# A change to a kernel

A Trainium2 kernel in raw Bass. Each change is traced through the code before it is run; then its result is given, and at the end why.

## The inputs

From the reference program:

~~~python
D_MODEL = 1024
BATCH = 1
SEQ = 512
DEPTH = 2
CTX_LEN = 256
GRID_W = 64
N_EVEN = (DEPTH + 1) // 2
N_ODD = DEPTH // 2
EPS = 1e-6
N_MOD = 6
D_FF = 4 * D_MODEL
C_HYENA = D_MODEL // 2
HYENA_ORDER = 2
HYENA_SHORT_W = 3
N_BANDS = 16
FILTER_EMB = 1 + 2 * N_BANDS
FILTER_HIDDEN = 64
DECAY_MIN = math.log(100.0) / 1.5
DECAY_MAX = math.log(100.0) / 0.3
DIFF_HEAD_DIM = 64
DIFF_V_DIM = 2 * DIFF_HEAD_DIM
DIFF_HEADS = (D_MODEL // 2) // DIFF_V_DIM
C_DIFF = DIFF_HEADS * DIFF_V_DIM
QK_WIDTH = DIFF_HEADS * 2 * DIFF_HEAD_DIM
HY_WIDTH = 3 * C_HYENA
D_EVEN_IN = HY_WIDTH + 2 * QK_WIDTH + C_DIFF
EVEN_SPLITS = (HY_WIDTH, HY_WIDTH + QK_WIDTH, HY_WIDTH + 2 * QK_WIDTH)
KV_START = HY_WIDTH + QK_WIDTH
ROPE_AXIS = DIFF_HEAD_DIM // 2
ROPE_BASE = 10000.0
Q_BLOCK = 128
D_RNN = 1280
RG_BLOCKS = 16
RG_BS = D_RNN // RG_BLOCKS
RG_CONV_W = 4
RG_CONV_LEFT = 2
RG_C = 8.0
kernel_name = 'hybrid_hyena_diffattn_rglru_dit'
~~~

The reference program's inputs, by name, type and shape:

~~~text
x: float32 [1, 512, 1024]
c: float32 [1, 1024]
ctx: float32 [1, 256, 1024]
c_ctx: float32 [1024]
ada_w: float32 [2, 1024, 6144]
ada_b: float32 [2, 6144]
norm1_g: float32 [2, 1024]
norm2_g: float32 [2, 1024]
mlp_w1: float32 [2, 1024, 4096]
mlp_w2: float32 [2, 4096, 1024]
final_g: float32 [1024]
ev_w_in: float32 [1, 1024, 3072]
ev_w_out: float32 [1, 1024, 1024]
hy_short_w: float32 [1, 3, 1536]
hy_short_b: float32 [1, 1536]
hy_f_w1: float32 [1, 33, 64]
hy_f_b1: float32 [1, 64]
hy_f_w2: float32 [1, 64, 64]
hy_f_b2: float32 [1, 64]
hy_f_w3: float32 [1, 64, 2048]
hy_f_b3: float32 [1, 2048]
hy_f_freq: float32 [1, 64]
hy_f_decay: float32 [1, 2, 2, 512]
hy_bias: float32 [1, 2, 512]
df_lq1: float32 [1, 64]
df_lk1: float32 [1, 64]
df_lq2: float32 [1, 64]
df_lk2: float32 [1, 64]
df_subln_g: float32 [1, 128]
od_w_in: float32 [1, 1024, 2560]
od_w_out: float32 [1, 1280, 1024]
rg_conv_w: float32 [1, 4, 1280]
rg_conv_b: float32 [1, 1280]
rg_wa: float32 [1, 2, 16, 80, 80]
rg_ba: float32 [1, 2, 1280]
rg_wx: float32 [1, 2, 16, 80, 80]
rg_bx: float32 [1, 2, 1280]
rg_lam: float32 [1, 2, 1280]
~~~

## The kernel

This version passes the check below. Parts that the changes do not touch are left out, as marked.

~~~python
import math
from contextlib import ExitStack
import numpy as np
import concourse.bass as bass
from concourse import mybir
F32 = mybir.dt.float32
F32R = mybir.dt.float32r
ALU = mybir.AluOpType
ACT = mybir.ActivationFunctionType
AX = mybir.AxisListType
P = 128
D = 1024
KT = D // P
LAT, CTX = 512, 256
TOK = LAT + CTX
TT = TOK // P
LT, CT = LAT // P, CTX // P
EPS = 1e-6
CH = 512
CHT = CH // P
HEADS = 4
HD = 64
DFF = 4096
DR = 1280
RT = DR // P
RB = 80
NCHUNK = 4
WCOLS = 256
RING = 4
LAM_INIT = 0.8 - 0.6 * math.exp(-0.3 * 0)
ADA_BLOCKS = 6 * D // WCOLS
# ... lines 32 to 40 left out
U_EVIN = 0
U_EVOUT = U_EVIN + 24
U_MLP0 = U_EVOUT + 8
U_ODIN = U_MLP0 + 64
U_ODOUT = U_ODIN + 20
U_MLP1 = U_ODOUT + 8
ADA_PER_CHUNK = ADA_BLOCKS // NCHUNK
ADA_LOAD = (1, 4, 6, 8, 12, 14)
ADA_AFTER = (1, 3, 5, 9, 11, 13)
TILES = {}
# ... lines 51 to 54 left out
    TILES[_name] = len(_order)
# ... lines 56 to 58 left out
    TILES[_name] = len(_order)
# ... lines 60 to 71 left out
FREED = []
# ... lines 73 to 82 left out
COL = {}
# ... lines 84 to 88 left out
CHUNK_T = 5
RECTS = []
PAIRS = []
# ... lines 92 to 101 left out
NP_ = len(PAIRS)
GATE_TILES = [(ch, d, m) for ch in range(2) for d in range(2) for m in range(CHUNK_T)]
# ... lines 104 to 133 left out
def backbone(nc, A, out):
    C = {n: A[n] for n in A if n.startswith("k_")}
    with ExitStack() as ctx:
        def sb(name, shape, at=ctx, dt=F32):
            return at.enter_context(nc.sbuf_tensor(name, shape, dt))
        def sem(name):
            return ctx.enter_context(nc.semaphore(name))
        XT = sb("XT", [P, KT, TOK])
        ring = sb("ring", [P, RING, KT * WCOLS])
        ident = sb("ident", [P, P])
        ones = sb("ones", [P, P])
# ... lines 145 to 148 left out
        rs = sb("rs", [P, TOK])
        tmpA = sb("tmpA", [P, 2, TOK])
        tmpB = sb("tmpB", [P, 2, TOK])
# ... lines 152 to 155 left out
        M = ctx.enter_context(nc.psum_tensor("M", [P, 4, 512], F32))
        Mf = M[:, :, :].rearrange("p a b -> p (a b)")
        with ExitStack() as s:
# ... lines 159 to 170 left out
            decay = sb("decay", [P, 2048], s)
            hyb = sb("hyb", [1, 1024], s)
# ... lines 173 to 179 stand in the diff
            with ExitStack() as s2:
                xin = sb("xin", [P, TT, D], s2)
            with ExitStack() as s2:
                hsum = sb("hsum", [P, TT, CH], s2)
                hdif = sb("hdif", [P, TT, CH], s2)
        with ExitStack() as s:
            vt = sb("vt", [P, TT, CH], s)
            qk = sb("qk", [P, 8, TOK], s)
            V = sb("V", [P, TT, CH], s)
            with ExitStack() as s2:
                xn = sb("xn", [P, 2, KT, TOK], s2, F32R)
# ... lines 191 to 195 left out
            with ExitStack() as s2:
                osb = sb("osb", [P, HEADS, TOK], s2)
                E = sb("E", [P, 4, TOK], s2)
                Am = sb("Am", [P, 2, TOK], s2)
                aT = sb("aT", [P, TT, TOK], s2)
                mx = sb("mx", [P, 48], s2)
# ... lines 202 to 207 stand in the diff
            con_ctx = sb("con_ctx", [P, 2, CT, CTX], s)
            KR = 2
# ... lines 210 to 213 left out
            Z = sb("Z", [P, 4, TOK], s)
            sb("keep_stats", [P, 4 * 48], s)
            x12 = sb("x12", [P, 8, TOK], s)
        with ExitStack() as s:
            mixr = sb("mixr", [P, 2, KT, TOK], s, F32R)
            sb("keep_osb2", [P, HEADS, TOK], s)
            ws_o = sb("ws_o", [P, 2, 2, KT * P], s, F32R)
        with ExitStack() as s:
            xm = sb("xm", [P, 2, KT, TOK], s, F32R)
            hT = sb("hT", [P, 2, 8, TOK], s, F32R)
            ws_m = sb("ws_m", [P, 2, 2, KT * P], s, F32R)
            araw = sb("araw", [P, KT * WCOLS], s)
            aacc1 = sb("aacc1", [P, 2, WCOLS], s)
        with ExitStack() as s:
            gel = sb("gel", [P, RT, LAT], s)
            xc = sb("xc", [P, RT, TOK], s)
            with ExitStack() as s2:
                xo = sb("xo", [P, 2, KT, TOK], s2, F32R)
                ws_d = sb("ws_d", [P, 2, 2, KT * P], s2, F32R)
# ... lines 233 to 240 left out
        with ExitStack() as s:
            sb("keep_gel", [P, RT, LAT], s)
            gelr = sb("gelr", [P, 2, RT, LAT], s, F32R)
            ws_g = sb("ws_g", [P, 2, 2, RT * P], s, F32R)
        with ExitStack() as s:
            xf = sb("xf", [P, KT, LAT], s)
# ... lines 247 to 260 left out
        wgd = nc.dram_tensor("wgd", (2, P, 2, 2, NP_, P), F32, kind="Internal").ap()
        x12d = nc.dram_tensor("x12d", (8, P, TOK), F32, kind="Internal").ap()
        w_in = [sem(f"w_in{i}") for i in range(RING)]
        wh_ready = sem("wh_ready")
        wl_ready = sem("wl_ready")
        ada_used = [sem("ada_used_dve"), sem("ada_used_pe")]
# ... lines 267 to 271 left out
        ada1_summed = sem("ada1_summed")
        y_full = sem("y_full")
# ... lines 274 to 279 stand in the diff
        h2_ready = sem("h2_ready")
        mix_hi = sem("mix_hi")
        mix_lo = sem("mix_lo")
        ss_copied = sem("ss_copied")
        acc_full = sem("acc_full")
        acc_free = {"a": sem("acc_free_act"), "d": sem("acc_free_dve")}
# ... lines 286 to 297 left out
        mod_ready = sem("mod_ready")
        hid_mm = sem("hid_mm")
        hid_arg = sem("hid_arg")
        hid_act = sem("hid_act")
# ... lines 302 to 306 left out
        kst_ready = sem("kst_ready")
        kst_out = [sem(f"kst_out{i}") for i in range(KS)]
        sq_ready = sem("sq_ready")
        ss_full = sem("ss_full")
        ms_ready = sem("ms_ready")
        rms_ready = sem("rms_ready")
# ... lines 313 to 319 left out
        rope_done = sem("rope_done")
# ... lines 321 to 344 left out
        wg_zero = sem("wg_zero")
        wg_built = sem("wg_built")
# ... lines 347 to 354 left out
        hh_ready = sem("hh_ready")
# ... lines 356 to 360 left out
        ada_steps = sem("ada_steps")
        dve_chain = sem("dve_chain")
        ot_sent = [sem(f"ot_sent{i}") for i in range(2)]
        def col(name, m=0):
            i, at, _ = COL[name]
            return cols[:, i, at + m:at + m + 1]
# ... lines 367 to 372 stand in the diff
        @block.sync
        def _(sp):
            def load_block(b, src, i=None, per=0):
                old = b - RING
                if old >= B_EVIN:
                    need = LAST_UNIT[old] + 1
                    sp.wait_ge(wl_ready, need if i is None else i * per + need)
                elif old >= 0:
                    sp.wait_ge(ada_used[old % 2], old // 2 + 1)
                _, kt, n = src.shape
                dst = ring[:, b % RING, 0:kt * n].rearrange("p (k n) -> p k n", k=kt)
# ... lines 384 to 441 left out
            def mlp_stream(b0, layer):
# ... lines 443 to 447 left out
                with sp.Fori(0, NCHUNK) as i:
                    for j in range(4):
                        load_block(b0 + j, w1c[bass.ds(i * 4 + j, 1)].rearrange("c p k n -> p (c k) n"), i, 16)
                    for j in range(4):
                        src = w2c[bass.ds(i, 1)].rearrange("c p k n -> p (c k) n")[:, :, j * WCOLS:(j + 1) * WCOLS]
# ... lines 453 to 470 left out
        def _(pe):
            def claim(n, i=None, per=0):
                if n >= 2:
                    by, k = FREED[n - 2]
                    pe.wait_ge(acc_free[by], k if i is None else i * per + k)
            def arrived(b):
                pe.wait_ge(w_in[b % RING], 16 * (b // RING + 1))
            def split(u, i=None, per=0):
                pe.wait_ge(wl_ready, u + 1 if i is None else i * per + u + 1)
            def project(n, u, rhs, kt=KT, both=True, ready=None):
                s = n % 2
# ... lines 482 to 488 stand in the diff
                                             start=(k == 0 and x == 0), stop=(k == kt - 1 and x == 2))
                return last
# ... lines 491 to 497 left out
            for k in range(KT):
                claim(k)
# ... lines 500 to 505 stand in the diff
                last = pe.matmul(Mf[0:64, a:z], fw1[:, :], feats[:, a:z], start=True, stop=True)
            last.then_inc(hid_mm, 1)
            pe.wait_ge(hid_act, 1)
# ... lines 509 to 511 left out
            def ada_columns(j, src, i=None):
                for m in range(2):
                    for c in range(2):
                        at = 4 * j + 2 * m + c
                        if i is not None:
                            at = i * (4 * ADA_PER_CHUNK) + at
# ... lines 518 to 520 left out
            def ada_pair(x):
# ... lines 522 to 528 left out
                last.then_inc(ada_used[1], 1)
            def ada_finish(x):
                pe.wait_ge(arow_ready, x + 1)
                for m in range(2):
                    at = 4 * (2 * x + 1) + 2 * m
                    last = pe.transpose(M[:, 3, at:at + 2], arow[0:2, m * P:(m + 1) * P], ident[0:2, 0:2])
                last.then_inc(arow_turned, 1)
# ... lines 536 to 541 stand in the diff
            for o in range(2):
                for t in range(TT):
# ... lines 544 to 546 left out
                    for f in range(2):
                        c0 = (2 * o + f) * CH
# ... lines 549 to 552 left out
                for tab, nt, t0 in ((fil_lat, LT, 0), (fil_ctx, CT, LT)):
                    for m in range(nt):
                        for part, src in ((0, hsum), (1, hdif)):
                            claim(kn)
                            for t in range(nt):
                                last = pe.matmul(acc[:, kn % 2, 0:CH], tab[:, part, t, m * P:(m + 1) * P],
                                                 src[:, t0 + t, :], start=(t == 0), stop=(t == nt - 1))
                            last.then_inc(acc_full, 1)
                            if part == 0:
                                ada_pair((kn - TILES["khat"]) // 2)
# ... lines 563 to 576 stand in the diff
                        pe.wait_ge(vt_ready, n0 + t - 1)
                    for c in range(CHT):
                        last = pe.transpose(M[:, t % 2, c * P:(c + 1) * P], src[:, c, t * P:(t + 1) * P], ident[:, :])
                    last.then_inc(vt_full, 1)
            def swapped(j):
                pe.wait_ge(qk_ready, j + 1)
                if j >= 2:
                    pe.wait_ge(rope_done, j - 1)
                pe.matmul(M[:, j % 2, :], swap[:, :], qk[:, j, 0:LAT], start=True, stop=True).then_inc(swap_full, 1)
            for j in range(24):
# ... lines 587 to 593 stand in the diff
                    to_time_major(stg, 0)
                if j == 9:
                    pe.wait_ge(acc_free["a"], FREED[TILES["v"] + 3][1])
# ... lines 597 to 654 left out
            for o in range(2):
# ... lines 656 to 667 left out
                for c in range(CHT):
# ... lines 669 to 676 left out
                    last.then_inc(acc_full, 1)
                if o == 0:
                    pe.wait_ge(acc_free["d"], FREED[TILES["inv0"] + 3][1])
                    to_time_major(Z, 2 * TT)
            for j in range(KT):
# ... lines 682 to 688 stand in the diff
                ada = 0
                with pe.Fori(0, NCHUNK) as i:
# ... lines 691 to 714 stand in the diff
            for ch in range(2):
                pe.wait_ge(ld_wg, 16 * (ch + 1))
                for d in range(2):
                    for m in range(CHUNK_T):
                        mine = [p for p, (c, _) in enumerate(PAIRS) if c == m]
                        for g in range(2):
# ... lines 721 to 726 left out
                            last.then_inc(acc_full, 1)
                            n += 1
            for j in range(KT):
# ... lines 730 to 741 stand in the diff
                claim(n)
                for k in range(KT):
                    last = pe.transpose(acc[:, n % 2, k * P:(k + 1) * P], xf[:, k, t * P:(t + 1) * P], ident[:, :])
                last.then_inc(acc_full, 1)
        @block.scalar
        def _(act):
            chain = [0]
            def link(ins):
                chain[0] += 1
                ins.then_inc(act_chain, 1)
                act.wait_ge(act_chain, chain[0])
            def full(n, i=None, per=0):
                act.wait_ge(acc_full, n + 1 if i is None else i * per + n + 1)
# ... lines 755 to 757 left out
            for k in range(KT):
                full(k)
                act.activation(XT[:, k, :], acc[:, k % 2, 0:TOK], ACT.Copy).then_inc(acc_free["a"], 1)
            for i in range(2):
# ... lines 762 to 767 stand in the diff
            act.activation(lams[:, 0:2], lams[:, 0:2], ACT.Exp).then_inc(lam_exp, 1)
            def hi_unit(u, i=None, per=0):
                b, raw = unit_raw(u)
                w = unit_ws(u)
                kt = RT if w is ws_g else KT
                k = 16 * (b // RING + 1)
                act.wait_ge(w_in[b % RING], k if i is None else i * 32 + k)
# ... lines 775 to 780 left out
            for o in range(2):
# ... lines 782 to 788 left out
                for m in range(12):
# ... lines 790 to 793 left out
                    act.activation(kst[:, kn % KS, :], acc[:, n % 2, 0:CH], ACT.Copy,
                                   scale=1.0 / (LAT if m < 8 else CTX)).then_inc(kst_ready, 1)
                    act.wait_ge(kst_ready, kn + 1)
                    act.sem_inc(acc_free["a"], 1)
                    if m % 2 == 0:
                        x = kn // 2
                        act.wait_ge(ada_used[1], x + 1)
                        if x >= 1:
# ... lines 802 to 818 stand in the diff
                        act.activation(dst[:, k, 0:w], tmpA[:, k % 2, 0:w], ACT.Copy, scale=col("final", k)
                                       ).then_inc(hi_ready, 1)
                        continue
                    for c, a, z in lat_ctx(both):
                        last = act.activation(dst[:, 0, k, a:z], tmpA[:, k % 2, a:z], ACT.Identity,
                                              scale=sc_n[:, layer, which, k, c:c + 1],
                                              bias=mods[:, layer, shift + k, c:c + 1])
                    last.then_inc(hi_ready, 1)
            for i in range(KS):
                act.wait_ge(kst_out[i], 16 * (24 // KS))
            act.wait_ge(h_sumdif, 2 * TT)
            act.wait_ge(mod_ready, 1)
# ... lines 831 to 837 stand in the diff
                    act.activation(dst[:, t, :], M[:, t % 2, :], ACT.Copy).then_inc(vt_ready, 1)
            for j in range(24):
                n = TILES["hyv"] + j
# ... lines 841 to 908 left out
            def mlp(n0, r0, both):
                w = TOK if both else LAT
                u0 = U_MLP0 if both else U_MLP1
                with act.Fori(0, NCHUNK) as i:
                    hi_unit(u0, i)
                    hi_unit(u0 + 1, i)
                    for j in range(8):
                        full(n0 + j, i, 16)
                        if j >= 2:
                            act.wait_ge(h2_ready, i * 8 + r0 + j - 1)
                        act.activation(tmpA[:, j % 2, 0:w], acc[:, (n0 + j) % 2, 0:w], ACT.Relu).then_inc(rl_ready, 1)
                        act.wait_ge(rl_ready, i * 8 + r0 + j + 1)
                        act.sem_inc(acc_free["a"], 1)
                        act.activation(hT[:, 0, j, 0:w], tmpA[:, j % 2, 0:w], ACT.Square).then_inc(h_ready, 1)
# ... lines 923 to 936 stand in the diff
                if j < RT:
                    act.activation(gel[:, j, :], acc[:, n % 2, 0:LAT], ACT.Gelu_apprx_tanh
                                   ).then_inc(acc_free["a"], 1)
                else:
                    act.activation(xc[:, j - RT, :], acc[:, n % 2, 0:TOK], ACT.Identity,
                                   scale=col("conv_w", RT + j), bias=col("conv_b", j - RT)).then_inc(u_mid, 1)
# ... lines 943 to 945 left out
            for group in GROUPS:
                for ch, d, m in group:
                    x = GATE_TILES.index((ch, d, m))
                    v = d * RT + CHUNK_T * ch + m
                    if x >= CHUNK_T:
                        act.wait_ge(hh_ready, x - CHUNK_T + 1)
                    for dst, bias in ((Rg, 0), (Ig, 1)):
                        full(n)
# ... lines 954 to 963 stand in the diff
                    if x >= 2:
                        act.wait_ge(bsq_ready, x - 1)
# ... lines 966 to 969 left out
                for ch, d, m in group:
                    x = GATE_TILES.index((ch, d, m))
                    act.wait_ge(bsq_ready, x + 1)
# ... lines 973 to 989 stand in the diff
                if t >= 2:
                    act.wait_ge(ot_sent[t % 2], 16 * (t // 2))
                act.activation(ot[:, t % 2, :], acc[:, n % 2, :], ACT.Copy).then_inc(out_ready, 1)
                act.wait_ge(out_ready, t + 1)
                act.sem_inc(acc_free["a"], 1)
        @block.vector
        def _(dve):
            chain = [0]
            def link(ins):
                chain[0] += 1
                ins.then_inc(dve_chain, 1)
                dve.wait_ge(dve_chain, chain[0])
            def full(n, i=None, per=0):
                dve.wait_ge(acc_full, n + 1 if i is None else i * per + n + 1)
# ... lines 1004 to 1006 left out
            for i in range(3):
                n = sum(x[1] for x in ROWS[i])
# ... lines 1009 to 1014 stand in the diff
            C3 = float(np.float32(2 * math.pi - C1 - C2))
            PI = float(np.nextafter(np.float32(math.pi), np.float32(0)))
            dve.wait_ge(ld_fil, 16 * 13)
# ... lines 1018 to 1023 stand in the diff
                link(dve.tensor_scalar(kk, kk, MAGIC, None, ALU.subtract))
# ... lines 1025 to 1030 stand in the diff
            link(dve.tensor_scalar(spl[:, 2, :], spl[:, 1, :], 2.0, None, ALU.add))
            link(dve.reciprocal(spl[:, 3, :], spl[:, 2, :]))
            link(dve.tensor_tensor(spl[:, 1, :], spl[:, 1, :], spl[:, 3, :], ALU.mult))
# ... lines 1034 to 1055 left out
            def modulation(l):
                src = M[:, 3, 0:96].rearrange("p (m c) -> p m c", c=2)
# ... lines 1058 to 1065 left out
            def ada_products(w, dst, step, then):
                for k in range(KT):
                    for c in range(2):
                        src = w[:, k * WCOLS:(k + 1) * WCOLS]
# ... lines 1070 to 1078 left out
            for o in range(2):
# ... lines 1080 to 1096 left out
                for x in range(o * TT, (o + 1) * TT):
                    b = 2 * x
                    dve.wait_ge(w_in[b % RING], 16 * (b // RING + 1))
                    if x >= 1:
                        dve.wait_ge(ada_full, x)
# ... lines 1102 to 1126 stand in the diff
                    dve.wait_ge(xr_ready, i * KT + k + 1)
                    for c, a, z in lat_ctx(both):
                        last = dve.tensor_scalar(tmpB[:, k % 2, a:z], tmpA[:, k % 2, a:z],
# ... lines 1130 to 1139 stand in the diff
                todo = [(tap, a, z) for _, a, z in lat_ctx(True) for tap in range(width) if tap != left]
                for x, (tap, a, z) in enumerate(todo):
# ... lines 1142 to 1151 left out
                taps(TILES["hyv"] + j, stg[:, j % 4, :], tap + 1, "short_w", 12, tap, 1, 3)
# ... lines 1153 to 1224 left out
            def mlp(n0, layer, both):
                by, k = FREED[n0 - 1]
                w = TOK if both else LAT
                h0 = 32 * layer
                with dve.Fori(0, NCHUNK) as i:
                    dve.wait_ge(acc_free["d"], i * 8 + k)
                    ada = 0
# ... lines 1232 to 1239 stand in the diff
                                              ).then_inc(h_steps, 1)
                            dve.wait_ge(h_steps, step)
                            dve.tensor_tensor(hT[:, 1, j, 0:w], tmpB[:, j % 2, 0:w],
                                              hT[:, 0, j, 0:w].bitcast(F32), ALU.subtract).then_inc(h2_ready, 1)
                            dve.wait_ge(h2_ready, i * 8 + h0 + j + 1)
# ... lines 1245 to 1250 stand in the diff
                                dve.wait_ge(ada1_summed, i * ADA_PER_CHUNK + ada)
                            else:
                                dve.wait_ge(ada1_summed, i * ADA_PER_CHUNK)
                            base = ada * (KT - 1)
                            def step(ins, k, i=i, base=base):
                                ins.then_inc(ada_steps, 1)
                                dve.wait_ge(ada_steps, i * (ADA_PER_CHUNK * (KT - 1)) + base + k + 1)
                            ada_products(araw[:, :], aacc1, step, ada_sum)
                            dve.wait_ge(ada_sum, i * ADA_PER_CHUNK + ADA_BLOCKS // 2 + ada + 1)
# ... lines 1260 to 1274 stand in the diff
                for ch, d, m in group:
                    x = GATE_TILES.index((ch, d, m))
                    s = x % CHUNK_T
# ... lines 1278 to 1282 left out
                for ch, d, m in group:
# ... lines 1284 to 1289 left out
                    if d == 0:
# ... lines 1291 to 1294 left out
                        dve.wait_ge(hh_ready, x + 1)
                    else:
                        link(dve.tensor_tensor_scan(hctx[:, ::-1], Rg[:, s, LAT:TOK][:, ::-1],
                                                    Ig[:, s, LAT:TOK][:, ::-1], 0.0, ALU.mult, ALU.add))
                        link(dve.tensor_tensor_scan(Tg[:, s, 0:LAT][:, ::-1], Rg[:, s, 0:LAT][:, ::-1],
                                                    Ig[:, s, 0:LAT][:, ::-1], hctx[:, 0:1], ALU.mult, ALU.add))
                        dve.tensor_tensor(hs[:, m, :], hs[:, m, :], Tg[:, s, 0:LAT], ALU.add).then_inc(hh_ready, 1)
# ... lines 1302 to 1312 stand in the diff
                _, raw = unit_raw(u)
                w = unit_ws(u)
                kt = RT if w is ws_g else KT
                pool.wait_ge(wh_ready, u + 1 if i is None else i * 16 + u + 1)
                hi = w[:, u % 2, 0, 0:kt * P].rearrange("p (k n) -> p k n", k=kt)
                lo = w[:, u % 2, 1, 0:kt * P].rearrange("p (k n) -> p k n", k=kt)
# ... lines 1319 to 1355 stand in the diff
                                   ).then_inc(mix_lo, 1)
            for j in range(KT):
                lo_unit(U_EVOUT + j)
            lo_stream(1, xm)
            adas = A["ada_w"][1].rearrange("(k p) (c n) -> c p k n", p=P, n=WCOLS)
            with pool.Fori(0, NCHUNK) as i:
                for j in range(16):
                    lo_unit(U_MLP0 + j, i)
                    if j in ADA_LOAD:
                        x = ADA_LOAD.index(j)
                        pool.wait_ge(ada_used[0], i * ADA_PER_CHUNK + ADA_BLOCKS // 2 + x)
# ... lines 1367 to 1378 stand in the diff
            for j in range(KT):
                lo_unit(U_ODOUT + j)
            lo_stream(3, xm, both=False)
# ... lines 1382 to 1398 left out
~~~

## The check

Each version is built for the chip and then run in the instruction-level simulator with its race detector on. The run must end, and the outputs must be finite and agree with the reference within bounds. A version can fail by a data race, a semaphore race, a deadlock, NaN or inf, wrong values, a read of memory that it has not written, or a refusal by the build. The simulator fills memory that was never written with NaN and refuses most reads of bytes that still belong to an earlier tile.

## Change 1, to the kernel above

~~~diff
--- before.py
+++ after.py
@@ -173,7 +173,6 @@
             env = sb("env", [P, 1, 2, CH], s)
             he = sb("he", [P, 1, 2, CH], s)
             KS = 4
-            env0 = sb("env0", [P, NP_ * P], s)
             kst = sb("kst", [P, KS, CH], s)
             aacc0 = sb("aacc0", [P, 2, WCOLS], s)
             arow = sb("arow", [2, WCOLS], s)
@@ -202,6 +201,8 @@
                 nmx = sb("nmx", [P, 48], s2)
                 sm = sb("sm", [P, 48], s2)
                 rec = sb("rec", [P, 48], s2)
+                sb("keep_x12", [P, 8, TOK], s2)
+                zero = sb("zero", [P, NP_ * P], s2)
         with ExitStack() as s:
             sb("keep_vt", [P, TT, CH], s)
             con_lat = sb("con_lat", [P, 2, LT, LAT], s)
@@ -274,6 +275,9 @@
         hi_ready = sem("hi_ready")
         hl_ready = sem("hl_ready")
         sq_added = sem("sq_added")
+        sq_mul = sem("sq_mul")
+        lo_dve = sem("lo_dve")
+        mlo_dve = sem("mlo_dve")
         x_out = [sem(f"x_out{i}") for i in range(4)]
         ld_x12 = sem("ld_x12")
         v_turned = sem("v_turned")
@@ -367,6 +371,10 @@
         def colrange(name, a, n):
             i, at, _ = COL[name]
             return cols[:, i, at + a:at + a + n]
+        def stream_ready(i, k):
+            return (hl_ready, 4 * i + k // 2 + 1) if k % 2 == 0 else (lo_dve, 4 * i + k // 2 + 1)
+        def mix_ready(i, k):
+            return (mix_lo, 4 * i + k // 2 + 1) if k % 2 == 0 else (mlo_dve, 4 * i + k // 2 + 1)
         def lat_ctx(both):
             return ((0, 0, LAT), (1, LAT, TOK)) if both else ((0, 0, LAT),)
         block = ctx.enter_context(nc.Block())
@@ -482,7 +490,7 @@
                 w = unit_ws(u)
                 for k in range(kt):
                     if ready is not None:
-                        pe.wait_ge(ready[0], ready[1](k))
+                        pe.wait_ge(*ready(k))
                     for _, a, z in lat_ctx(both):
                         for x, (hw, hx) in enumerate(((0, 0), (0, 1), (1, 0))):
                             last = pe.matmul(acc[:, s, a:z], w[:, u % 2, hw, k * P:(k + 1) * P], rhs[:, hx, k, a:z],
@@ -500,6 +508,11 @@
                 for t in range(TT):
                     last = pe.transpose(acc[:, k % 2, t * P:(t + 1) * P], xin[:, t, k * P:(k + 1) * P], ident[:, :])
                 last.then_inc(acc_full, 1)
+            def sum_squares(passes, both=True):
+                pe.wait_ge(sq_added, KT * passes)
+                for _, a, z in lat_ctx(both):
+                    last = pe.matmul(Mf[:, a:z], ones[:, :], rs[:, a:z], start=True, stop=True)
+                last.then_inc(ss_full, 1)
             pe.wait_ge(ld_fil, 16 * 13)
             pe.wait_ge(cols_ready, 1)
             for a, z in ((0, LAT), (LAT, TOK)):
@@ -536,6 +549,9 @@
                 pe.wait_ge(ada_sum, x + 1)
                 ada_columns(2 * x, aacc0).then_inc(ada_full, 1)
             pe.wait_ge(silu_ready, 1)
+            pe.wait_ge(hid_arg, 2)
+            sum_squares(1)
+            pe.wait_ge(ms_ready, 1)
             pe.wait_ge(hid_act, 2)
             pe.wait_ge(ones_set, 1)
             kn = TILES["khat"]
@@ -563,14 +579,6 @@
                             else:
                                 ada_finish((kn - TILES["khat"]) // 2)
                             kn += 1
-            def sum_squares(both=True):
-                norms[0] += 1
-                pe.wait_ge(sq_added, KT * norms[0])
-                for _, a, z in lat_ctx(both):
-                    last = pe.matmul(Mf[:, a:z], ones[:, :], rs[:, a:z], start=True, stop=True)
-                last.then_inc(ss_full, 1)
-            norms = [0]
-            sum_squares()
             def to_time_major(src, n0):
                 for t in range(TT):
                     if t >= 2:
@@ -587,7 +595,7 @@
                 n = TILES["hyv"] + j
                 split(U_EVIN + j)
                 claim(n)
-                project(n, U_EVIN + j, xn, ready=(hl_ready, lambda k: k + 1) if j == 0 else None
+                project(n, U_EVIN + j, xn, ready=(lambda k: stream_ready(0, k)) if j == 0 else None
                         ).then_inc(acc_full, 1)
                 if j == 5:
                     pe.wait_ge(acc_free["d"], FREED[TILES["hyv"] + 3][1])
@@ -682,7 +690,7 @@
                 n = TILES["wout"] + j
                 split(U_EVOUT + j)
                 claim(n)
-                project(n, U_EVOUT + j, mixr, ready=(mix_lo, lambda k: k + 1) if j == 0 else None
+                project(n, U_EVOUT + j, mixr, ready=(lambda k: mix_ready(0, k)) if j == 0 else None
                         ).then_inc(acc_full, 1)
             def mlp(u0, n0, layer, both):
                 h0 = 32 * layer
@@ -691,24 +699,22 @@
                     for j in range(16):
                         split(u0 + j, i, 16)
                         claim(n0 + j, i, 8)
-                        ready = (h2_ready, lambda k: i * 8 + h0 + k + 1) if j == 8 else None
+                        ready = (lambda k: (h2_ready, i * 8 + h0 + k + 1)) if j == 8 else None
+                        if j == 0:
+                            ready = lambda k: stream_ready(1 + 2 * layer, k)
                         project(n0 + j, u0 + j, xm if j < 8 else hT, both=both, ready=ready).then_inc(acc_full, 1)
                         if layer == 0 and j - 2 in ADA_AFTER:
                             pe.wait_ge(ada_sum, i * ADA_PER_CHUNK + ADA_BLOCKS // 2 + ada + 1)
                             ada_columns(ada, aacc1, i).then_inc(ada1_summed, 1)
                             ada += 1
-            def mlp_ready(n):
-                for k in range(KT):
-                    pe.wait_ge(hl_ready, n * KT + k + 1)
-            sum_squares()
-            mlp_ready(1)
+            sum_squares(2)
             mlp(U_MLP0, TILES["mlp0"], 0, True)
-            sum_squares()
+            sum_squares(6)
             for j in range(2 * RT):
                 n = TILES["g"] + j
                 split(U_ODIN + j)
                 claim(n)
-                project(n, U_ODIN + j, xo, both=(j >= RT), ready=(hl_ready, lambda k: 2 * KT + k + 1) if j == 0 else None
+                project(n, U_ODIN + j, xo, both=(j >= RT), ready=(lambda k: stream_ready(2, k)) if j == 0 else None
                         ).then_inc(acc_full, 1)
             pe.wait_ge(acc_free["d"], FREED[TILES["g"] + 2 * RT - 1][1])
             n = TILES["gates"]
@@ -730,12 +736,11 @@
                 n = TILES["odout"] + j
                 split(U_ODOUT + j)
                 claim(n)
-                project(n, U_ODOUT + j, gelr, kt=RT, both=False, ready=(mix_lo, lambda k: KT + k + 1) if j == 0 else None
+                project(n, U_ODOUT + j, gelr, kt=RT, both=False, ready=(lambda k: mix_ready(1, k)) if j == 0 else None
                         ).then_inc(acc_full, 1)
-            sum_squares(both=False)
-            mlp_ready(3)
+            sum_squares(7, both=False)
             mlp(U_MLP1, TILES["mlp1"], 1, False)
-            sum_squares(both=False)
+            sum_squares(11, both=False)
             pe.wait_ge(hi_ready, 5 * KT)
             for t in range(LT):
                 n = TILES["out"] + t
@@ -762,6 +767,9 @@
                 act.wait_ge(hid_arg, i + 1)
                 dst = hid[:, 0, :] if i == 0 else h2aug[0:64, :]
                 act.activation(dst, hid[:, 1, :], ACT.Sin).then_inc(hid_act, 1)
+                if i == 1:
+                    act.wait_ge(ms_ready, 1)
+                    act.activation(rs[:, :], rs[:, :], ACT.Sqrt).then_inc(rms_ready, 1)
             act.wait_ge(sp_in, 1)
             act.activation(spl[:, 1, :], spl[:, 0, :], ACT.Exp, scale=-1.0).then_inc(sp_exp, 1)
             act.wait_ge(lam_arg, 1)
@@ -802,17 +810,13 @@
                             act.wait_ge(arow_turned, x)
                         act.activation(arow[:, :], M[0:2, 2, 0:WCOLS], ACT.Copy).then_inc(arow_ready, 1)
                     kn += 1
-            def normalise(i, dst, layer, which, both=True, final=False):
+            def root(i, both=True):
+                w = TOK if both else LAT
+                act.wait_ge(ms_ready, i + 1)
+                act.activation(rs[:, 0:w], rs[:, 0:w], ACT.Sqrt).then_inc(rms_ready, 1)
+            def upper(i, dst, layer, which, both=True, final=False):
                 w = TOK if both else LAT
                 shift = 24 * which
-                for k in range(KT):
-                    if k >= 2 or i >= 1:
-                        act.wait_ge(sq_added, i * KT + k - 1)
-                    if k == 0 and i >= 1:
-                        act.wait_ge(hl_ready, i * KT)
-                    act.activation(tmpA[:, k % 2, 0:w], XT[:, k, 0:w], ACT.Square).then_inc(sq_ready, 1)
-                act.wait_ge(ms_ready, i + 1)
-                act.activation(rs[:, 0:w], rs[:, 0:w], ACT.Sqrt).then_inc(rms_ready, 1)
                 for k in range(KT):
                     act.wait_ge(xr_ready, i * KT + k + 1)
                     if final:
@@ -831,7 +835,7 @@
             act.wait_ge(acc_free["a"], FREED[TILES["khat"] + 23][1])
             hi_unit(U_EVIN)
             hi_unit(U_EVIN + 1)
-            normalise(0, xn, 0, 0)
+            upper(0, xn, 0, 0)
             def take_turned_channels(dst, n0):
                 for t in range(TT):
                     act.wait_ge(vt_full, n0 + t + 1)
@@ -923,14 +927,14 @@
                         hi_unit(u0 + j + 2, i)
                     for j in range(10, 16):
                         hi_unit(u0 + j, i)
-            act.wait_ge(acc_free["d"], FREED[TILES["wout"] + KT - 1][1])
-            normalise(1, xm, 0, 1)
+            root(1)
+            upper(1, xm, 0, 1)
             mlp(TILES["mlp0"], 0, True)
-            act.wait_ge(mod_ready, 2)
-            act.wait_ge(acc_free["d"], FREED[TILES["g"] - 1][1])
             hi_unit(U_ODIN)
             hi_unit(U_ODIN + 1)
-            normalise(2, xo, 1, 0)
+            root(2)
+            act.wait_ge(mod_ready, 2)
+            upper(2, xo, 1, 0)
             for j in range(2 * RT):
                 n = TILES["g"] + j
                 full(n)
@@ -954,10 +958,7 @@
                         act.activation(dst[:, x % CHUNK_T, :], acc[:, n % 2, 0:TOK], ACT.Tanh, scale=0.5,
                                        bias=gbias[:, bias, v:v + 1]).then_inc(acc_free["a"], 1)
                         n += 1
-                act.wait_ge(acc_free["a"], FREED[n - 1][1])
-                for ch, d, m in group:
-                    x = GATE_TILES.index((ch, d, m))
-                    v = d * RT + CHUNK_T * ch + m
+                    act.wait_ge(acc_free["a"], FREED[n - 1][1])
                     r = Rg[:, x % CHUNK_T, :]
                     act.activation(Tg[:, x % CHUNK_T, :], r, ACT.Tanh, scale=spl[:, 6, v:v + 1],
                                    bias=spl[:, 6, v:v + 1]).then_inc(tg_ready, 1)
@@ -973,17 +974,16 @@
                     act.activation(Tg[:, x % CHUNK_T, :], Tg[:, x % CHUNK_T, :], ACT.Sqrt, scale=0.25
                                    ).then_inc(b_root, 1)
             for k in range(RT):
-                if k == 0:
-                    act.wait_ge(hh_ready, 4 * CHUNK_T)
+                act.wait_ge(hh_ready, 4 * CHUNK_T)
                 act.wait_ge(yo_ready, RT)
                 act.activation(gelr[:, 0, k, :], gel[:, k, :], ACT.Copy).then_inc(mix_hi, 1)
             for j in range(KT):
                 hi_unit(U_ODOUT + j)
-            act.wait_ge(acc_free["d"], FREED[TILES["odout"] + KT - 1][1])
-            normalise(3, xm, 1, 1, both=False)
+            root(3, both=False)
+            upper(3, xm, 1, 1, both=False)
             mlp(TILES["mlp1"], 32, False)
-            act.wait_ge(acc_free["d"], FREED[TILES["out"] - 1][1])
-            normalise(4, xf, 1, 0, both=False, final=True)
+            root(4, both=False)
+            upper(4, xf, 1, 0, both=False, final=True)
             for t in range(LT):
                 n = TILES["out"] + t
                 full(n)
@@ -1009,6 +1009,28 @@
                 last = dve.tensor_copy(cols[:, i, 0:n], M[:, 0, i * P:i * P + n])
             last.then_inc(cols_ready, 1)
             dve.wait_ge(cols_ready, 1)
+            def squares(p, k, both=True, i=None):
+                w = TOK if both else LAT
+                def at(value, per):
+                    return value if i is None else i * per + value
+                if k == 0:
+                    if p:
+                        dve.wait_ge(sq_added, at(8 * p, 8))
+                    dve.tensor_tensor(rs[:, 0:w], XT[:, 0, 0:w], XT[:, 0, 0:w], ALU.mult).then_inc(sq_added, 1)
+                else:
+                    dve.tensor_tensor(tmpB[:, k % 2, 0:w], XT[:, k, 0:w], XT[:, k, 0:w], ALU.mult).then_inc(sq_mul, 1)
+                    dve.wait_ge(sq_mul, at(7 * p + k, 7))
+                    dve.wait_ge(sq_added, at(8 * p + k, 8))
+                    dve.tensor_tensor(rs[:, 0:w], rs[:, 0:w], tmpB[:, k % 2, 0:w], ALU.add).then_inc(sq_added, 1)
+            def root(i, both=True):
+                w = TOK if both else LAT
+                dve.wait_ge(ss_full, i + 1)
+                dve.tensor_scalar(rs[:, 0:w], Mf[:, 0:w], 1.0 / D, EPS, ALU.mult, ALU.add).then_inc(ms_ready, 1)
+                dve.wait_ge(rms_ready, i + 1)
+                link(dve.reciprocal(rs[:, 0:w], rs[:, 0:w]))
+            for k in range(KT):
+                dve.wait_ge(acc_free["a"], FREED[TILES["xt"] + k][1])
+                squares(0, k)
             MAGIC = 1.5 * 2.0 ** 23
             C1 = 6.28125
             C2 = float(np.float32(np.round((2 * math.pi - C1) * 2 ** 21) / 2 ** 21))
@@ -1018,6 +1040,8 @@
             link(dve.scalar_tensor_tensor(decay[:, :], decay[:, :], -1.0, decay[:, :], ALU.mult, ALU.max))
             for i in range(2):
                 dve.wait_ge(hid_mm, i + 1)
+                if i == 1:
+                    dve.wait_ge(hid_act, 1)
                 x, kk = hid[:, 1, :], hid[:, 2, :]
                 link(dve.tensor_scalar(x, Mf[0:64, 0:TOK], fvec[:, i:i + 1], fvec[:, 2:3], ALU.add, ALU.mult))
                 link(dve.tensor_scalar(kk, x, 1.0 / (2 * math.pi), MAGIC, ALU.mult, ALU.add))
@@ -1025,6 +1049,7 @@
                 for cc in (C1, C2, C3):
                     link(dve.scalar_tensor_tensor(x, kk, -cc, x, ALU.mult, ALU.add))
                 dve.tensor_scalar(x, x, PI, -PI, ALU.min, ALU.max).then_inc(hid_arg, 1)
+            root(0)
             lam = colrange("lam", 0, 20)
             dve.scalar_tensor_tensor(spl[:, 0, :], lam, -1.0, lam, ALU.mult, ALU.max).then_inc(sp_in, 1)
             dve.wait_ge(sp_exp, 1)
@@ -1102,25 +1127,19 @@
                     ada_products(ring[:, b % RING, :], aacc0, lambda ins, k: link(ins), ada_sum)
                     dve.wait_ge(ada_sum, x + 1)
                     dve.sem_inc(ada_used[0], 1)
-            def normalise(i, layer, which, both=True, final=False):
+            def lower(i, k, dst, both):
+                w = TOK if both else LAT
+                dve.wait_ge(hi_ready, i * KT + k + 1)
+                dve.tensor_tensor(dst[:, 1, k, 0:w], tmpB[:, k % 2, 0:w], dst[:, 0, k, 0:w].bitcast(F32),
+                                  ALU.subtract).then_inc(lo_dve, 1)
+            def stream(i, dst, layer, which, both=True, final=False):
                 w = TOK if both else LAT
                 shift = 24 * which
-                for k in range(KT):
-                    dve.wait_ge(sq_ready, i * KT + k + 1)
-                    if k == 0:
-                        dve.tensor_copy(rs[:, 0:w], tmpA[:, 0, 0:w]).then_inc(sq_added, 1)
-                    else:
-                        dve.wait_ge(sq_added, i * KT + k)
-                        dve.tensor_tensor(rs[:, 0:w], rs[:, 0:w], tmpA[:, k % 2, 0:w], ALU.add).then_inc(sq_added, 1)
-                dve.wait_ge(ss_full, i + 1)
-                dve.tensor_scalar(rs[:, 0:w], Mf[:, 0:w], 1.0 / D, EPS, ALU.mult, ALU.add).then_inc(ms_ready, 1)
-                dve.wait_ge(rms_ready, i + 1)
-                link(dve.reciprocal(rs[:, 0:w], rs[:, 0:w]))
                 for k in range(KT):
                     if k >= 2:
                         dve.wait_ge(hi_ready, i * KT + k - 1)
                         if not final:
-                            dve.wait_ge(hl_ready, i * KT + k - 1)
+                            dve.wait_ge(*stream_ready(i, k - 2))
                     dve.tensor_tensor(tmpA[:, k % 2, 0:w], XT[:, k, 0:w], rs[:, 0:w], ALU.mult).then_inc(xr_ready, 1)
                     if final:
                         continue
@@ -1130,10 +1149,17 @@
                                                  sc_n[:, layer, which, k, c:c + 1],
                                                  mods[:, layer, shift + k, c:c + 1], ALU.mult, ALU.add)
                     last.then_inc(y_full, 1)
+                    if k % 2:
+                        dve.wait_ge(y_full, i_full(i) + k + 1)
+                        lower(i, k, dst, both)
+            def i_full(i):
+                return i * KT
             dve.wait_ge(ada_full, TT * 2)
             modulation(0)
             dve.wait_ge(mod_ready, 1)
-            normalise(0, 0, 0)
+            dve.wait_ge(acc_full, TILES["hyv"])
+            dve.wait_ge(kst_ready, 24)
+            stream(0, xn, 0, 0)
             def taps(n, dst, mid, name, tiles, j, left, width):
                 full(n)
                 dve.wait_ge(u_mid, mid)
@@ -1232,8 +1258,9 @@
                     for j in range(16):
                         if j < 8:
                             dve.wait_ge(rl_ready, i * 8 + h0 + j + 1)
-                            if j >= 2 or layer == 0:
-                                dve.wait_ge(hl_ready, 2 * KT if layer == 0 else 4 * KT)
+                            dve.wait_ge(*stream_ready(1 + 2 * layer, KT - 2))
+                            dve.wait_ge(*stream_ready(1 + 2 * layer, KT - 1))
+                            dve.wait_ge(sq_added, i * 8 + 8 * (7 if layer else 2))
                             dve.wait_ge(h_ready, i * 8 + h0 + j + 1)
                             step = i * 16 + 2 * j + 1 + hsteps[0]
                             dve.tensor_tensor(tmpB[:, j % 2, 0:w], tmpA[:, j % 2, 0:w], tmpA[:, j % 2, 0:w], ALU.mult
@@ -1245,6 +1272,8 @@
                             dve.sem_inc(h_steps, 1)
                         else:
                             residual(n0 + j, j - 8, layer, 40, both, i)
+                            dve.wait_ge(acc_free["d"], i * 8 + FREED[n0 + j][1])
+                            squares(7 if layer else 2, j - 8, both, i)
                         if layer == 0 and j in ADA_AFTER:
                             dve.wait_ge(ada_in, i * (16 * ADA_PER_CHUNK) + 16 * (ada + 1))
                             if ada >= 1:
@@ -1260,15 +1289,26 @@
                             dve.sem_inc(ada_used[0], 1)
                             ada += 1
                 hsteps[0] += 64
+            def mix_lower(i, k, src, dst):
+                dve.wait_ge(mix_hi, 8 * i + k + 1)
+                dve.tensor_tensor(dst[:, 1, k, :], src, dst[:, 0, k, :].bitcast(F32), ALU.subtract
+                                  ).then_inc(mlo_dve, 1)
+            for k in range(1, KT, 2):
+                mix_lower(0, k, Z[:, k, :] if k < 4 else osb[:, k - 4, :], mixr)
             hsteps = [0]
             for m in range(KT):
                 residual(TILES["wout"] + m, m, 0, 16, True)
-            normalise(1, 0, 1)
+                dve.wait_ge(acc_free["d"], FREED[TILES["wout"] + m][1])
+                squares(1, m)
+            root(1)
+            dve.wait_ge(acc_full, TILES["wout"] + KT)
+            stream(1, xm, 0, 1)
             mlp(TILES["mlp0"], 0, True)
             dve.wait_ge(ada1_summed, ADA_BLOCKS)
             modulation(1)
             dve.wait_ge(mod_ready, 2)
-            normalise(2, 1, 0)
+            root(2)
+            stream(2, xo, 1, 0)
             for j in range(RT):
                 taps(TILES["x"] + j, xc[:, j, :], 12 + j + 1, "conv_w", RT, j, 2, 4)
             for group in GROUPS:
@@ -1302,11 +1342,18 @@
                         dve.wait_ge(hh_ready, x + 1)
                         dve.tensor_tensor(gel[:, t, :], gel[:, t, :], hs[:, m, :], ALU.mult).then_inc(yo_ready, 1)
                         dve.wait_ge(yo_ready, CHUNK_T * ch + m + 1)
+            for k in range(1, RT, 2):
+                mix_lower(1, k, gel[:, k, :], gelr)
             for m in range(KT):
                 residual(TILES["odout"] + m, m, 1, 16, False)
-            normalise(3, 1, 1, both=False)
+                dve.wait_ge(acc_free["d"], FREED[TILES["odout"] + m][1])
+                squares(6, m, both=False)
+            root(3, both=False)
+            dve.wait_ge(acc_full, TILES["odout"] + KT)
+            stream(3, xm, 1, 1, both=False)
             mlp(TILES["mlp1"], 1, False)
-            normalise(4, 1, 0, both=False, final=True)
+            root(4, both=False)
+            stream(4, xf, 1, 0, both=False, final=True)
         @block.gpsimd
         def _(pool):
             def lo_unit(u, i=None):
@@ -1319,37 +1366,38 @@
                 pool.tensor_tensor(lo, raw, hi.bitcast(F32), ALU.subtract).then_inc(wl_ready, 1)
             def lo_stream(i, dst, both=True):
                 w = TOK if both else LAT
-                for k in range(KT):
+                for k in range(0, KT, 2):
                     pool.wait_ge(hi_ready, i * KT + k + 1)
                     pool.wait_ge(y_full, i * KT + k + 1)
                     pool.tensor_tensor(dst[:, 1, k, 0:w], tmpB[:, k % 2, 0:w], dst[:, 0, k, 0:w].bitcast(F32),
                                        ALU.subtract).then_inc(hl_ready, 1)
-            pool.memset(env0[:, :], 0.0).then_inc(wg_zero, 1)
-            pool.wait_ge(wg_zero, 1)
-            for ch in range(2):
-                pool.dma_start(wgd[ch].rearrange("p d g n c -> p (d g n c)").rearrange("p (a b) -> p a b", a=4),
-                               env0[:, :].rearrange("p (a b) -> p a b", a=1).broadcast_to([P, 4, NP_ * P])
-                               ).then_inc(wg_built, 16)
-            pool.wait_ge(wg_built, 32)
             for n in range(24):
                 o, r = divmod(n, 12)
                 f, part = divmod(r, 2)
                 pool.wait_ge(kst_ready, n + 1)
                 pool.dma_start(khat[o, f, :, part, :], kst[:, n % KS, :]).then_inc(kst_out[n % KS], 16)
-                for x in range(n * 4 * len(RECTS) // 24, (n + 1) * 4 * len(RECTS) // 24):
-                    ch, g, x = x // (2 * len(RECTS)), x // len(RECTS) % 2, x % len(RECTS)
-                    b, r0, r1, c0, c1 = RECTS[x]
-                    w = (A["rg_wa"], A["rg_wx"])[g]
-                    p = PAIRS.index((c0 // P, r0 // P))
-                    src = w[0, :, 8 * ch + b, r0 - RB * b:r1 - RB * b, c0 - RB * b:c1 - RB * b]
-                    dst = wgd[ch, r0 % P:r0 % P + r1 - r0, :, g, p, c0 % P:c0 % P + c1 - c0]
-                    pool.dma_start(dst, src.rearrange("d r c -> r d c")).then_inc(wg_built, 16)
             lo_unit(U_EVIN)
             lo_unit(U_EVIN + 1)
             lo_stream(0, xn)
             for j in range(2, 24):
                 lo_unit(U_EVIN + j)
-            for k in range(KT):
+            pool.wait_ge(acc_full, TILES["qk"] + 8)
+            pool.wait_ge(rope_done, 8)
+            pool.memset(zero[:, :], 0.0).then_inc(wg_zero, 1)
+            pool.wait_ge(wg_zero, 1)
+            for ch in range(2):
+                pool.dma_start(wgd[ch].rearrange("p d g n c -> p (d g n c)").rearrange("p (a b) -> p a b", a=4),
+                               zero[:, :].rearrange("p (a b) -> p a b", a=1).broadcast_to([P, 4, NP_ * P])
+                               ).then_inc(wg_built, 16)
+            pool.wait_ge(wg_built, 32)
+            for ch in range(2):
+                for g, w in enumerate((A["rg_wa"], A["rg_wx"])):
+                    for b, r0, r1, c0, c1 in RECTS:
+                        p = PAIRS.index((c0 // P, r0 // P))
+                        src = w[0, :, 8 * ch + b, r0 - RB * b:r1 - RB * b, c0 - RB * b:c1 - RB * b]
+                        dst = wgd[ch, r0 % P:r0 % P + r1 - r0, :, g, p, c0 % P:c0 % P + c1 - c0]
+                        pool.dma_start(dst, src.rearrange("d r c -> r d c")).then_inc(wg_built, 16)
+            for k in range(0, KT, 2):
                 pool.wait_ge(mix_hi, k + 1)
                 src = Z[:, k, :] if k < 4 else osb[:, k - 4, :]
                 pool.tensor_tensor(mixr[:, 1, k, :], src, mixr[:, 0, k, :].bitcast(F32), ALU.subtract
@@ -1367,12 +1415,14 @@
                         pool.dma_start(araw[:, :].rearrange("p (k n) -> p k n", k=KT),
                                        adas[bass.ds(i * ADA_PER_CHUNK + x, 1)].rearrange("c p k n -> p (c k) n")
                                        ).then_inc(ada_in, 16)
+            pool.wait_ge(wl_ready, U_ODIN)
+            pool.wait_ge(acc_full, TILES["g"])
             lo_unit(U_ODIN)
             lo_unit(U_ODIN + 1)
             lo_stream(2, xo)
             for j in range(2, 2 * RT):
                 lo_unit(U_ODIN + j)
-            for k in range(RT):
+            for k in range(0, RT, 2):
                 pool.wait_ge(mix_hi, KT + k + 1)
                 pool.tensor_tensor(gelr[:, 1, k, :], gel[:, k, :], gelr[:, 0, k, :].bitcast(F32), ALU.subtract
                                    ).then_inc(mix_lo, 1)
~~~

### Trace

Step 1. Hunks in order.
- Hunk 1 drops `env0`, so `kst`, `aacc0`, `arow`, `xin`, `hsum` and `hdif` move down.
- Hunk 2 adds `keep_x12` and `zero` in the attention scope.
- Hunk 3 adds semaphores `sq_mul`, `lo_dve`, `mlo_dve`; hunk 4 adds `stream_ready` and `mix_ready`.
- PE hunks: `project` takes a callable; `sum_squares` takes a pass count, and its first call moves ahead of the filter work (M banks 0-1); `mlp_ready` is gone.
- ACT hunks: Square passes removed, `root`/`upper` split, four waits on `acc_free["d"]` dropped, the `mod_ready` 2 wait moved behind `hi_unit(U_ODIN + 1)`, gate tanh loops merged.
- DVE hunks: `squares`, `root`, `stream`, `lower`, `mix_lower`.
- Pool hunks: lo parts only for even k, `wgd` construction moved, new waits before `lo_unit(U_ODIN)`.

Step 2. Do the `sq_added` counts agree? Pass 0 gives 8, pass 1 gives 16, and mlp0 is `squares(2, j - 8, both, i)`, four trips: 24, 32, 40, 48. `sum_squares(6)` waits 48. Pass 6 gives 56 for `sum_squares(7)`. mlp1 adds 32, giving 88 = 8·11. `sq_mul`: p=2, i=0, k=1 waits 15, after 14 from passes 0 and 1; i=3, k=7 waits 14+7+21 = 42. p=6, k=1 waits 43. These agree.

Step 3. Split lo counts. Stream i gives 4 to `hl_ready` and 4 to `lo_dve`. For i=1, k=7: `lo_dve` 8; for i=3, k=6: `hl_ready` 16. The mix halves give 4 then 5 each; `mix_ready(1, 9)` asks `mlo_dve` 4+4+1 = 9, and `mix_lower(1, 9)` waits `mix_hi` 18 = 8+10. Counts match their sources.

Step 4. Early norm: can it hang? ACT does Sin i=1 before `act.wait_ge(ms_ready, 1)`; PE waits `hid_arg` 2, then `sq_added` 8. DVE finishes the squares before its filter loop and increments `hid_arg` twice before `root(0)`. PE then gives `ss_full`, DVE gives `ms_ready`, ACT gives `rms_ready`. No circle in the printed lines. The `silu_ready` producer and the fill of `ones` are left out, so neither is settled here. M banks 0-1 are free of hidden-layer reads once `hid_arg` is 2.

Step 5. `stream` buffers. At k=2, `tmpA[:, 0]` is rewritten after `hi_ready` i·8+1 and `tmpB[:, 0]` after `hl_ready` 4i+1. At k=3, `lo_dve` 4i+1 covers DVE's own subtraction. At k=7 the waits name k=5. After the stream, the mlp waits both `KT - 2` and `KT - 1` before touching `tmpB`. `rs` is rewritten only after `root` has seen `ss_full`, so PE has read it.

Step 6. `zero` placement, in bytes from the base of the scopes: `vt` 12288 + `qk` 24576 + `V` 12288 = 49152; `osb` 12288, `E` 12288, `Am` 6144, `aT` 18432 reach 98304; stats 768; `keep_x12` 24576 reaches 123648. The 640-wide chunk has 13 tile pairs, so `zero` is 6656 and ends at 130304. The persistent total cannot be formed from the print. Its DMAs end with `pool.wait_ge(wg_built, 32)` before the rectangles are written. Whether the tile order makes `TILES["qk"] + 8` the last input tile is left out.

Step 7. ACT around `root(1)`, `root(3)`, `root(4)`: does losing `acc_free["d"]` expose `xm` or `xf`? `ms_ready` follows `ss_full`, which follows every earlier matmul on PE (matmuls complete in program order, as the Trainium skill's TensorE page states) and all DVE squares, which follow the residuals. `upper` writes afterwards, so this closes.

Step 8. The third place differs. After mlp0, ACT now runs `hi_unit(U_ODIN)` and `hi_unit(U_ODIN + 1)` before `root(2)` and before `act.wait_ge(mod_ready, 2)`. Where does `ws_d` lie? mlp scope: `xm` 0-49152, `hT` 49152-98304, `ws_m` 98304-114688, `araw` 114688-122880, `aacc1` to 124928. Odd scope: `gel` 10·512·4 = 20480, `xc` 10·768·4 = 30720 to 51200, `xo` to 100352, `ws_d` 100352-116736. Units: `U_MLP0` = 32, `U_ODIN` = 96, so unit 97 has slot 1. Its lo part, `w[:, 1, 1]`, is 112640-116736. It overlaps the first 2048 bytes of `araw`, the k=0 and k=1 weights.

Step 9. What orders Pool's write of that lo part behind the last use of `araw`? Pool's waits are `pool.wait_ge(wl_ready, U_ODIN)` (its own work), `pool.wait_ge(acc_full, TILES["g"])`, then `wh_ready` 97 and 98 inside `lo_unit`. The last user is ada block 5 of trip i=3: Pool issues the DMA at j=14 (`ADA_LOAD`), DVE waits `ada_in` after residual j=13 (`ADA_AFTER`) and runs `ada_products(araw[:, :], ...)`.

Step 10. Does the last `acc_full` imply that those products are over? PE at i=3: at j=13 it waits `ada_sum` for the block with `j - 2` = 11, the fifth. At j=14, `12` is not in `ADA_AFTER`. At j=15 it claims the accumulator freed by residual 13, projects and does `.then_inc(acc_full, 1)`; only afterwards comes the `ada_sum` wait for `j - 2` = 13. Residual 13 frees its accumulator before DVE begins the sixth products. So `acc_full` can reach `TILES["g"]` with DVE still reading `araw`, or with the `araw` DMA, whose `ada_in` Pool never waits for, still landing.

Step 11. Could `wh_ready` 98 carry the order? The printed part of `hi_unit` waits only on `w_in`; its lines 775 to 780 are left out, but no printed line ties it to DVE's sixth block. Formerly `mod_ready` 2 (after `ada1_summed` 24 and `modulation(1)`) and `acc_free["d"]` for tile g-1 stood in front. Both now come too late for unit 97: Pool's lo write can precede them. The DVE reads of `araw` and Pool's write of `ws_d` are unordered, and so is the DMA write.

Step 12. Remaining places. `mix_lower` writes `mixr` and `gelr` behind the same `mix_hi` that Pool uses. In the gate loop, `Tg` per x still waits the tile's own `acc_free["a"]`. `aacc1` starts at 122880, past `ws_d`. Operands of the new DVE instructions are legal: one PSUM input at most, all starting at partition 0.

Step 13. Weighing: the arithmetic of counts holds and no hang is visible. The fault is the early `ws_d` fill over `araw`, unordered on every schedule by the printed waits, though on an ordinary timing the values may survive. A race detector that follows semaphores should report it. The residual doubt is the hidden lines of `hi_unit`. The forecast is a data race.

Verdict before the run: it fails with a data race (chance of passing: 27 in 100).

### Result

The version failed with a data race.

~~~text
RaceCondition: Single-core race (core 0)
WRITE(ws_d) without proper synchronization with prior op READ(araw) which is DVE instruction #1299, but this WRITE is only synchronized with DVE instructions through #1295.
Prior Instruction I-9584 : DVE TensorScalarPtr out=[dt.float32@aacc1_set+256:[[512, 128], [1, 256]]] in=[dt.float32@araw_set:[[2048, 128], [1, 256]], dt.float32@silu_c_set+1:[[16, 128], [1, 1]]] op0=AluOpType.mult reverse0=False op1=AluOpType.bypass reverse1=False apply_transpose=False is_tensor_scalar_addr=False is_scalar_tensor_tensor=False is_tensor_tensor_scan=False negate_second_output=False  update:S[ada_steps]++1
Current Instruction I-10902 :  PL TensorTensor wait:S[wh_ready]>=98 out=[dt.float32r@ws_d_set+3072:[[4096, 128], [1, 1024]]] in=[dt.float32@ring_set+128:[[8192, 128], [256, 8], [1, 128]], dt.float32@ws_d_set+2048:[[4096, 128], [1, 1024]]] op=AluOpType.subtract  update:S[wl_ready]++1
~~~

## Trying a fix

Steps 8 to 11 found this fault. The message's `ws_d_set+3072` with `wh_ready` 98 is unit 97's lo part, and DVE #1299 is an `araw` product, beyond #1295. Pool needs the last release of `araw`: `ada_used[0]` reaches 12 + 24 = 36 after block six. Unit 96 and both hi parts miss `araw`.

~~~diff
--- before.py
+++ after.py
@@ -1418,4 +1418,5 @@
             pool.wait_ge(wl_ready, U_ODIN)
             pool.wait_ge(acc_full, TILES["g"])
+            pool.wait_ge(ada_used[0], ADA_BLOCKS // 2 + ADA_BLOCKS)
             lo_unit(U_ODIN)
             lo_unit(U_ODIN + 1)
~~~

The increment to 36 follows DVE's wait on the last `ada_sum`, and that DVE block began after `ada_in`, so both the reads and the DMA write precede Pool's lo parts. No sixth-block step needs unit 96 or 97, so no circle appears. The count is exact and final. The risk is a later fault in the merged gate loop, the odd mix or the second mlp, where left-out lines matter. Chance of passing: 75 in 100.

The patched version passed the check.

The run confirms that the wait for 36 removes the reported race and that no later fault stops the version; it was not run on a chip. The wait cures the fault by ordering the last `araw` use before Pool's write. It also holds back unit 96's low part, which misses `araw`, so that overlap with the sixth block is given up. Placed between the two `lo_unit` calls, the wait would keep that overlap and still stand before unit 97's low part; that placement was not run. No run tested the other hunks alone.

## Why change 1 failed

The deciding rule, that engines run in parallel and are ordered only by semaphores, is in the Trainium skill's overview, which calls unsynchronised access to the same memory a real hazard. Before the change, ACT waited for `mod_ready` 2 ahead of `hi_unit(U_ODIN)`, and `modulation(1)` follows all the products on DVE. A chip could take overwritten weights into layer 1's modulation; not run.

The trace in hindsight. The forecast of a data race was right. Steps 8 to 10 decided it, and they hold. Step 11 rested in part on the left-out lines of `hi_unit`; the message settles that doubt, since the write waits on `wh_ready` and still lacks the order with DVE. One detail of step 11 is false: of the two former waits only the one for `mod_ready` 2 now comes later, while the `acc_free["d"]` wait for tile g-1 is removed, and its order reaches ACT through `ms_ready` in `root(2)`. Either way, it comes after both `hi_unit` calls. Step 11's further claim of an unordered `araw` DMA write is not named by the message; the printed waits support it, and the repair orders it too through `ada_in`. Steps 4 and 6 left `silu_ready`, the fill of `ones`, the tile order and the space total open. The patched version keeps those lines and passes, which settles them as far as the check goes.

To carry over. When a wait ahead of the first write into a scope that reuses earlier bytes is removed or moved behind that write, lay out both scopes in bytes. Check that the remaining waits cover the last reads and writes of each overlapped buffer, DMA writes and work placed after the final `acc_full` increment included.
